# Broadcasting the GLA inverse standard deviation across partitions with a float32r matmul on a hi/lo split instead of an fp32 matmul

A Trainium2 kernel in raw Bass, reviewed for correctness before it was run.

## The reference

~~~python
import jax, jax.numpy as jnp
from jax import lax
import numpy as np
D_MODEL = 1024
BATCH = 1
SEQ = 256
DEPTH = 2
DEC_BATCH = 8
DEC_SEQ = 16
PAST_LEN = 128
CHUNK = 64
H_A = 4
DH_A = 64
H_B = 4
DK_B = 64
DV_B = 128
GATE_RANK = 16
GATE_TAU = 16.0
GLA_BLOCK = 64
H_C = 4
DH_C = 64
H_IDX = 4
D_IDX = 64
TOPK_MAX = 256
D_FF = 2816
SB_BLOCK = 128
DSA_BLOCK = 64
MACARON_W = 0.5
EPS = 1e-6
MIX_WIDTH = H_A * DH_A + H_B * DV_B + H_C * DH_C
IN_COLS = (H_A * DH_A, H_A * DH_A, H_A * DH_A,
           H_B * DK_B, H_B * DK_B, H_B * DV_B, H_B * DV_B, GATE_RANK,
           H_C * DH_C, DH_C, DH_C, H_IDX * D_IDX, D_IDX, H_IDX)
D_IN = sum(IN_COLS)
SPLIT_POINTS = tuple(int(v) for v in np.cumsum(IN_COLS)[:-1])
kernel_name = 'hybrid_stream_encoder_step'
def rms_norm(x, g):
    xf = x.astype(jnp.float32)
    y = xf * lax.rsqrt(jnp.mean(xf * xf, axis=-1, keepdims=True) + EPS)
    return (y * g.astype(jnp.float32)).astype(x.dtype)
def swiglu(h, w_up, w_down):
    gate, up = jnp.split(h @ w_up, 2, axis=-1)
    return (jax.nn.silu(gate) * up) @ w_down
def sweep_query_blocks(fn, qs, qpos, blk):
    B, T = qs[0].shape[:2]
    if T <= blk or T % blk:
        return fn(qs, qpos)
    nb = T // blk
    split = lambda a: jnp.moveaxis(a.reshape(B, nb, blk, *a.shape[2:]), 1, 0)
    out = lax.map(lambda args: fn(args[0], args[1]), (tuple(split(a) for a in qs), qpos.reshape(nb, blk)))
    return jnp.moveaxis(out, 0, 1).reshape(B, T, *out.shape[3:])
def stick_breaking_block(q, qpos, k, v, kpos):
    z = jnp.einsum('bqhd,blhd->bhql', q, k).astype(jnp.float32) * (DH_A ** -0.5)
    mask = kpos[None, :] < qpos[:, None]
    log_beta = jax.nn.log_sigmoid(z)
    log_keep = jnp.where(mask, jax.nn.log_sigmoid(-z), 0.0)
    cum = jnp.cumsum(log_keep, axis=-1)
    log_w = log_beta + cum[..., -1:] - cum
    w = jnp.where(mask, jnp.exp(log_w), 0.0)
    return jnp.einsum('bhql,blhd->bqhd', w.astype(v.dtype), v)
def dsa_block(qs, qpos, k, v, k_idx, kpos, n_sel):
    q, q_idx, w_idx = qs
    admissible = (kpos[None, :] // CHUNK) <= (qpos[:, None] // CHUNK)
    s = jnp.einsum('bqhd,bld->bqhl', q_idx, k_idx).astype(jnp.float32) * (D_IDX ** -0.5)
    score = jnp.einsum('bqh,bqhl->bql', w_idx.astype(jnp.float32), jax.nn.relu(s))
    score = jnp.where(admissible[None], score, -jnp.inf)
    _, idx = lax.top_k(score, n_sel)
    gather = jax.vmap(lambda rows, ids: rows[ids])
    k_sel = gather(k, idx)
    v_sel = gather(v, idx)
    valid = (kpos[idx] // CHUNK) <= (qpos[None, :, None] // CHUNK)
    logits = jnp.einsum('bqhd,bqnd->bqhn', q, k_sel).astype(jnp.float32) * (DH_C ** -0.5)
    logits = jnp.where(valid[:, :, None, :], logits, -jnp.inf)
    p = jax.nn.softmax(logits, axis=-1)
    return jnp.einsum('bqhn,bqnd->bqhd', p.astype(v.dtype), v_sel)
def gla_recurrence(q, k, v, log_a, s0, blk):
    B, T, H, _ = q.shape
    DV = v.shape[-1]
    if T % blk:
        blk = T
    nb = T // blk
    f32 = jnp.float32
    rs = lambda a: jnp.moveaxis(a.astype(f32).reshape(B, nb, blk, *a.shape[2:]), 1, 0)
    tri = jnp.tril(jnp.ones((blk, blk), bool))[None, :, :, None, None]
    def step(S, xs):
        qb, kb, vb, ab = xs
        b = jnp.cumsum(ab, axis=1)
        decay = jnp.exp(jnp.where(tri, b[:, :, None] - b[:, None, :], -jnp.inf))
        att = jnp.einsum('bthd,bshd,btshd->bhts', qb, kb, decay)
        o = jnp.einsum('bhts,bshv->bthv', att, vb) + jnp.einsum('bthd,bhdv->bthv', qb * jnp.exp(b), S)
        b_last = b[:, -1]
        S_new = jnp.exp(b_last)[..., None] * S + jnp.einsum('bshd,bshv->bhdv', kb * jnp.exp(b_last[:, None] - b), vb)
        return S_new, o
    s_fin, o = lax.scan(step, s0.astype(f32), (rs(q), rs(k), rs(v), rs(log_a)))
    return jnp.moveaxis(o, 0, 1).reshape(B, T, H, DV), s_fin.astype(s0.dtype)
def token_mixing(h, past_k_sb, past_v_sb, past_k_dsa, past_v_dsa, past_k_idx, gla_state,
                 w_in, w_gate, b_gate, g_gla, w_out):
    B, T, _ = h.shape
    P = past_k_sb.shape[1]
    (qa, ka, va, qb, kb, vb, rb, gb, qc, kc, vc, qi, ki, wi) = jnp.split(h @ w_in, SPLIT_POINTS, axis=-1)
    heads = lambda a, n: a.reshape(B, T, n, -1)
    kpos = jnp.arange(P + T, dtype=jnp.int32)
    qpos = P + jnp.arange(T, dtype=jnp.int32)
    ka, va = heads(ka, H_A), heads(va, H_A)
    k_all = jnp.concatenate([past_k_sb, ka], axis=1)
    v_all = jnp.concatenate([past_v_sb, va], axis=1)
    o_a = sweep_query_blocks(lambda qs, pos: stick_breaking_block(qs[0], pos, k_all, v_all, kpos),
                             (heads(qa, H_A),), qpos, SB_BLOCK)
    log_a = jax.nn.log_sigmoid((gb @ w_gate + b_gate).astype(jnp.float32)) / GATE_TAU
    o_b, s_new = gla_recurrence(heads(qb, H_B) * (DK_B ** -0.5), heads(kb, H_B), heads(vb, H_B),
                                heads(log_a, H_B), gla_state, GLA_BLOCK)
    o_b = rms_norm(o_b, g_gla.reshape(H_B, DV_B)).reshape(B, T, -1).astype(h.dtype) * jax.nn.silu(rb)
    kc_all = jnp.concatenate([past_k_dsa, kc], axis=1)
    vc_all = jnp.concatenate([past_v_dsa, vc], axis=1)
    ki_all = jnp.concatenate([past_k_idx, ki], axis=1)
    n_sel = min(TOPK_MAX, (P + T) // 4)
    o_c = sweep_query_blocks(lambda qs, pos: dsa_block(qs, pos, kc_all, vc_all, ki_all, kpos, n_sel),
                             (heads(qc, H_C), heads(qi, H_IDX), wi * (H_IDX ** -0.5)), qpos, DSA_BLOCK)
    o = jnp.concatenate([o_a.reshape(B, T, -1), o_b, o_c.reshape(B, T, -1)], axis=-1)
    return o @ w_out, (ka, va, kc, vc, ki, s_new)
def encoder_layer(x, c, past_k_sb, past_v_sb, past_k_dsa, past_v_dsa, past_k_idx, gla_state,
                  w_ada, b_ada, gains, w_f1_in, w_f1_out, w_f2_in, w_f2_out, w_in, w_gate, b_gate, g_gla, w_out):
    mod = jax.nn.silu(c) @ w_ada + b_ada
    sh1, sc1, ga1, sh2, sc2, ga2, sh3, sc3, ga3 = [m[:, None, :] for m in jnp.split(mod, 9, axis=-1)]
    h = rms_norm(x, gains[0]) * (1 + sc1) + sh1
    x = x + MACARON_W * ga1 * rms_norm(swiglu(h, w_f1_in, w_f1_out), gains[1])
    h = rms_norm(x, gains[2]) * (1 + sc2) + sh2
    y, rows = token_mixing(h, past_k_sb, past_v_sb, past_k_dsa, past_v_dsa, past_k_idx, gla_state,
                           w_in, w_gate, b_gate, g_gla, w_out)
    x = x + ga2 * rms_norm(y, gains[3])
    h = rms_norm(x, gains[4]) * (1 + sc3) + sh3
    x = x + MACARON_W * ga3 * rms_norm(swiglu(h, w_f2_in, w_f2_out), gains[5])
    return x, rows
def setup_inputs(seed: int = 0) -> dict:
    key = jax.random.key(seed)
    ks = jax.random.split(key, 24)
    nrm = lambda k, shape, s: jax.random.normal(k, shape, jnp.float32) * s
    return {
        'x_prompt': nrm(ks[0], (BATCH, SEQ, D_MODEL), 1.0),
        'x_sample': nrm(ks[1], (DEC_BATCH, DEC_SEQ, D_MODEL), 1.0),
        'cache_k_sb': nrm(ks[2], (DEPTH, DEC_BATCH, PAST_LEN, H_A, DH_A), 1.0),
        'cache_v_sb': nrm(ks[3], (DEPTH, DEC_BATCH, PAST_LEN, H_A, DH_A), 1.0),
        'cache_k_dsa': nrm(ks[4], (DEPTH, DEC_BATCH, PAST_LEN, DH_C), 1.0),
        'cache_v_dsa': nrm(ks[5], (DEPTH, DEC_BATCH, PAST_LEN, DH_C), 1.0),
        'cache_k_idx': nrm(ks[6], (DEPTH, DEC_BATCH, PAST_LEN, D_IDX), 1.0),
        'state_gla': nrm(ks[7], (DEPTH, DEC_BATCH, H_B, DK_B, DV_B), 0.5),
        'c_prompt': nrm(ks[8], (BATCH, D_MODEL), 1.0),
        'c_sample': nrm(ks[9], (DEC_BATCH, D_MODEL), 1.0),
        'w_ada': nrm(ks[10], (DEPTH, D_MODEL, 9 * D_MODEL), 0.5 * D_MODEL ** -0.5),
        'b_ada': nrm(ks[11], (DEPTH, 9 * D_MODEL), 0.01),
        'norm_gains': 1.0 + nrm(ks[12], (DEPTH, 6, D_MODEL), 0.05),
        'w_ffn1_in': nrm(ks[13], (DEPTH, D_MODEL, 2 * D_FF), D_MODEL ** -0.5),
        'w_ffn1_out': nrm(ks[14], (DEPTH, D_FF, D_MODEL), D_FF ** -0.5),
        'w_ffn2_in': nrm(ks[15], (DEPTH, D_MODEL, 2 * D_FF), D_MODEL ** -0.5),
        'w_ffn2_out': nrm(ks[16], (DEPTH, D_FF, D_MODEL), D_FF ** -0.5),
        'w_in': nrm(ks[17], (DEPTH, D_MODEL, D_IN), D_MODEL ** -0.5),
        'w_gla_gate': nrm(ks[18], (DEPTH, GATE_RANK, H_B * DK_B), GATE_RANK ** -0.5),
        'b_gla_gate': nrm(ks[19], (DEPTH, H_B * DK_B), 0.1),
        'gla_norm': 1.0 + nrm(ks[20], (DEPTH, H_B * DV_B), 0.05),
        'w_out': nrm(ks[21], (DEPTH, MIX_WIDTH, D_MODEL), MIX_WIDTH ** -0.5),
    }
def reference(x_prompt, x_sample, cache_k_sb, cache_v_sb, cache_k_dsa, cache_v_dsa, cache_k_idx, state_gla,
              c_prompt, c_sample, w_ada, b_ada, norm_gains, w_ffn1_in, w_ffn1_out, w_ffn2_in, w_ffn2_out,
              w_in, w_gla_gate, b_gla_gate, gla_norm, w_out):
    bp = x_prompt.shape[0]
    dt = x_prompt.dtype
    empty_past = (jnp.zeros((bp, 0, H_A, DH_A), dt), jnp.zeros((bp, 0, H_A, DH_A), dt),
                  jnp.zeros((bp, 0, DH_C), dt), jnp.zeros((bp, 0, DH_C), dt),
                  jnp.zeros((bp, 0, D_IDX), dt), jnp.zeros((bp, H_B, DK_B, DV_B), state_gla.dtype))
    xp, xs = x_prompt, x_sample
    acc_p, acc_s = [], []
    for l in range(DEPTH):
        w_l = (w_ada[l], b_ada[l], norm_gains[l], w_ffn1_in[l], w_ffn1_out[l], w_ffn2_in[l], w_ffn2_out[l],
               w_in[l], w_gla_gate[l], b_gla_gate[l], gla_norm[l], w_out[l])
        xp, rows_p = encoder_layer(xp, c_prompt, *empty_past, *w_l)
        xs, rows_s = encoder_layer(xs, c_sample, cache_k_sb[l], cache_v_sb[l], cache_k_dsa[l], cache_v_dsa[l],
                                   cache_k_idx[l], state_gla[l], *w_l)
        acc_p.append(rows_p)
        acc_s.append(rows_s)
    field = lambda acc, i: jnp.stack([r[i] for r in acc], axis=0)
    new_k_sb_p, new_v_sb_p = field(acc_p, 0), field(acc_p, 1)
    new_k_dsa_p, new_v_dsa_p, new_k_idx_p = field(acc_p, 2), field(acc_p, 3), field(acc_p, 4)
    new_gla_p = field(acc_p, 5)
    new_k_sb_s, new_v_sb_s = field(acc_s, 0), field(acc_s, 1)
    new_k_dsa_s, new_v_dsa_s, new_k_idx_s = field(acc_s, 2), field(acc_s, 3), field(acc_s, 4)
    new_gla_s = field(acc_s, 5)
    return (xp, xs, new_k_sb_p, new_v_sb_p, new_k_dsa_p, new_v_dsa_p, new_k_idx_p, new_gla_p,
            new_k_sb_s, new_v_sb_s, new_k_dsa_s, new_v_dsa_s, new_k_idx_s, new_gla_s)
_drawn_inputs = setup_inputs
def setup_inputs(seed=0):
    import zlib
    import numpy as np
    out = dict(_drawn_inputs(seed))
    spreads = {}
    factors = {}
    for name, (base, spread) in spreads.items():
        noise = np.random.default_rng([zlib.crc32(name.encode()), seed]).standard_normal(out[name].shape)
        drawn = base * np.exp(spread * noise) if base else spread * noise
        out[name] = __import__('jax').numpy.asarray(drawn.astype(out[name].dtype))
    for name, factor in factors.items():
        out[name] = (out[name] * factor).astype(out[name].dtype)
    return out
~~~

## The kernel before

This version passed the check below.

Parts that the change does not touch are left out, as marked.

~~~python
from contextlib import ExitStack
import concourse.bass as bass
from concourse import mybir
ALU = mybir.AluOpType
ACT = mybir.ActivationFunctionType
F32 = mybir.dt.float32
F32R = mybir.dt.float32r
AX = mybir.AxisListType.X
P = 128
EPS = 1e-6
MACARON_W = 0.5
GATE_TAU = 16.0
NEG_MASKED = -3.0e38
NEG_TAKEN = -3.4e38
TAKEN_BELOW = -3.3e38
LOGIT_OFF = -1.0e30
class Signal:
    def __init__(self, ctx, nc, name, per_layer, step=1, start=0, before=0):
        self.sem = ctx.enter_context(nc.semaphore(name))
        self.per_layer, self.step, self.start, self.before = per_layer, step, start, before
    def credit(self, engine):
        engine.sem_inc(self.sem, self.start)
    def at(self, layer, n):
        return layer * (self.per_layer * self.step) + (n * self.step + (self.start + self.before * self.step))
def encoder_program(nc, T):
    x_prompt, x_sample = T["x_prompt"], T["x_sample"]
    _, SEQ, D = x_prompt.shape
    B, S, _ = x_sample.shape
    DEPTH, _, PAST, HA, DH = T["cache_k_sb"].shape
    HB, DK, DV = T["state_gla"].shape[2:]
    FF = T["w_ffn1_out"].shape[1]
    RANK = T["w_gla_gate"].shape[1]
    NSEQ = 1 + B
    DIN = T["w_in"].shape[2]
    N_SEL_P = SEQ // 4
    N_SEL_S = (PAST + S) // 4
    QSCALE = float(DH) ** -0.5
    NP, NS = SEQ, B * S
    N = NP + NS
    TT = N // P
    KD = D // P
    KF = FF // P
    CH = 64
    LP = 32
    NBP = NP // LP
    NK = PAST + 2 * S
    PAIRS = B // 2
    assert (D, N, NP, NS, PAST, S, B, DH, DV, DK, HA, HB) == (1024, 384, 256, 128, 128, 16, 8, 64, 128, 64, 4, 4)
    C_RB_END = 2304
    C_GB, C_QC, C_KV, C_QI, C_KI = C_RB_END, C_RB_END + RANK, C_RB_END + RANK + 256, C_RB_END + RANK + 384, C_RB_END + RANK + 640
    assert C_KI + 68 == DIN
    QA, KA, VA, QB, KB, VB, RB, QC, QI, KV, KI = 0, 2, 4, 6, 8, 10, 14, 18, 20, 22, 23
    NU = 24
    GB_ROW = 96
    WI_ROW = 64
    WIN_TILES = (KV, QI, QC, QA, KA, VA, QB, KB, VB, VB + 2, RB, RB + 2)
    TM_TILES = [KA, KA + 1, VA, VA + 1, VB, VB + 1, VB + 2, VB + 3, KV, KI]
    TM_KA, TM_VA, TM_VB, TM_KV, TM_KI = 0, 256, 512, 1024, 1152
    TM_W = 128 * len(TM_TILES)
    U_F1IN, U_F1OUT = 0, KF
    U_WIN = U_F1OUT + KF // 2
    U_WOUT = U_WIN + NU // 2
    U_F2IN = U_WOUT + KD // 2
    U_F2OUT = U_F2IN + KF
    UNITS = U_F2OUT + KF // 2
    assert UNITS % 2 == 0
    WOUT_CHUNKS = (6, 0, 2, 4)
    TILES = (2, 0, 1)
    Y_BANK = (2, 0, 4)
    PT_BANK = (0, 1, 2, 3)
    IN_BANK = (4, 2)
    ADA_BANK, ADA_BANK_B = 6, 7
    HEAD = 2
    LOOP_F1 = ((0, 2, 4), (1, 4, 2))
    GAP_F1 = ((6, 7), (6, 7))
    GAP_OUT = 8
# ... lines 77 to 79 left out
    N_MODS = 18
    R0, R1, S0, G0, G1, G2, G3, G4 = range(8)
    TWO = (R0, R1, R0, R1)
    ADA_SLOT = [(R0, R1, S0, G0), (G1, G2, G3, G4)]
# ... lines 84 to 96 left out
    LAST = DEPTH - 1
    with ExitStack() as ctx:
        base = (nc.sbuf_base + 63) // 64 * 64
        cursor = [base]
        def place(name, shape, dt=F32, at=None):
# ... lines 102 to 105 left out
            if at is None:
                at = cursor[0]
                cursor[0] += size
            return nc.alloc_sbuf_tensor_at(name, shape, dt, offset=at)
        x = place("x", [P, TT, D])
        act_hi = place("act_hi", [P, KD, N], F32R)
# ... lines 112 to 117 left out
        stage_at = cursor[0]
        w_ada_sb = [place(f"w_ada_sb{i}", [P, 2, 1024]) for i in range(2)]
        stage_end = cursor[0]
        mod = place("mod", [P, 9, KD, NSEQ])
        silu_cT = place("silu_cT", [P, KD, 32])
        params = place("params", [P, P])
        w_gate_sb = place("w_gate_sb", [P, 256])
        head = w_gate_sb[0:24, 0:P]
        params_t = place("params_t", [P, P + 24])
        ident = place("ident", [P, P])
        stat = place("stat", [P, 8 * TT])
        ones_v = place("ones_v", [P, P])
        causal = place("causal", [P, P])
        gla_mask = place("gla_mask", [P, 2, P])
        restart = place("restart", [P, N])
        spread = place("spread", [P, P])
        sb_mask_c = place("sb_mask_c", [32, 32])
        sb_mask = place("sb_mask", [P, 32])
        own_step = place("own_step", [P, 32])
        head_rows = place("head_rows", [P, P])
        other_seq = place("other_seq", [P, 32])
        parity = place("parity", [P, 2])
        ones_row = place("ones_row", [P, 256])
        mixing_at = cursor[0]
        rstd = place("rstd", [P, N])
        sq = place("sq", [P, 2, N])
        sumsq = place("sumsq", [P, N])
        scaled = place("scaled", [P, N])
        cumdecay = place("cumdecay", [P, 2, N])
        ada_rows = place("ada_rows", [P, 256])
        small = place("small", [P, 64])
        gate_low = [rstd[:], sumsq[:]]
        qa_bd = [t[:, 0:B * 32].rearrange("p (b r) -> p b r", r=32) for t in (rstd, sumsq)]
        snT = sq[:].rearrange("p a n -> p (a n)")[:, 0:PAIRS * P].rearrange("p (i r) -> p i r", r=P)
        arena = cursor[0]
        def overlay(offset):
            at = [arena + offset]
            def put(name, shape, dt=F32):
                size = 4
                for n in shape[1:]:
                    size *= n
                t = nc.alloc_sbuf_tensor_at(name, shape, dt, offset=at[0])
                at[0] += (size + 31) // 32 * 32
                assert at[0] <= nc.sbuf_usable_end, (name, at[0] - nc.sbuf_usable_end)
# ... lines 162 to 179 left out
        put = overlay(KF * N * 4)
        w_ada_slot = [*w_ada_sb, nc.alloc_sbuf_tensor_at("w_ada_s0", [P, 2, 1024], F32, offset=mixing_at), w_ada_g0,
                      *[put(f"w_ada_g{i}", [P, 2, 1024]) for i in (1, 2, 3, 4)]]
        ada_rows_b = nc.alloc_sbuf_tensor_at("ada_rows_b", [P, 256], F32, offset=mixing_at + 8192)
        assert mixing_at + 9216 <= cursor[0] - 4 * 256 - 4 * 64
        own_tok = [spare_tok[:], gate_tok[:, 0, :], gate_tok[:, 1, :]]
        put = overlay(0)
        U = put("U", [P, NU, N])
        TM = put("TM", [P, TT, TM_W])
# ... lines 189 to 191 left out
        tile_at = lambda u: u * N * 4
        k_sb_raw = nc.alloc_sbuf_tensor_at("k_sb_raw", [P, B, 2 * P], F32, offset=stage_at)
        kc_raw = nc.alloc_sbuf_tensor_at("kc_raw", [P, B, 2, DH], F32, offset=stage_at + 8192)
        ki_raw = nc.alloc_sbuf_tensor_at("ki_raw", [P, B, 2, DH], F32, offset=stage_at + 12288)
        assert stage_end - stage_at == 16384
        put = overlay(phase)
# ... lines 198 to 206 left out
        off = put("off", [P, N + NK])
        dsa_at = score_at[0] + 3 * (N + NK) * 4
        dsa_w = put("dsa_w", [P, HA, N])
        put = overlay(dsa_at)
        relu_p = put("relu_p", [P, 2, N])
        relu_s = put("relu_s", [P, PAIRS, NK])
        w_sel = scaled[:, 0:P]
        put = overlay(score_at[0])
        dsa_sw = put("dsa_sw", [P, PAIRS, NK])
        dsa_wT = nc.alloc_sbuf_tensor_at("dsa_wT", [P, HA, N], F32, offset=stage_at + 8192)
        dsa_swT = nc.alloc_sbuf_tensor_at("dsa_swT", [P, PAIRS, P], F32, offset=stage_at + 8192 + HA * N * 4)
        dsa_out = nc.alloc_sbuf_tensor_at("dsa_out", [P, 2, N], F32, offset=stage_at + 8192)
        k_rows = nc.alloc_sbuf_tensor_at("k_rows", [P, 4, 256], F32, offset=stage_at + 8192 + 2 * N * 4)
        gstate = nc.alloc_sbuf_tensor_at("gstate", [P, B, 2, DV], F32, offset=stage_at)
        put = overlay(phase)
        kaT = put("kaT", [P, 2, B, P])
        va_past = put("va_past", [P, B, 2 * P])
        put("apart", [P, 2, B, 32])
        rest = put("rest", [P, HA, N + 2])
        rest_s = put("rest_s", [P, PAIRS, NK + 1])
        last_std = put("last_std", [P, N])
        put = overlay(phase)
        sb_wT = put("sb_wT", [P, HA, N])
        sb_swT = put("sb_swT", [P, PAIRS, P])
        put = overlay(phase + (2 * B * P + B * 2 * P + 2 * B * 32) * 4)
        gstate_new = put("gstate_new", [P, B, 2, DV])
        put = overlay(tile_at(VA))
        keep_s = put("keep_s", [P, PAIRS, NK])
        sample_rows = keep_s[:].rearrange("p i k -> p (i k)")[:, 0:PAIRS * P]
        put = overlay(tile_at(VB))
        keep = put("keep", [P, HA, N])
        put = overlay(tile_at(QA))
        gla_out = put("gla_out", [P, HB, N])
        assert U_WOUT % 2 == 1
        att = nc.alloc_sbuf_tensor_at("att", [P, TT, HB * P], F32, offset=w_split_at[0])
        first_sqs = nc.alloc_sbuf_tensor_at("first_sqs", [P, 2, N], F32, offset=w_split_at[1])
        gla_sqs = [first_sqs[:, 0, :], first_sqs[:, 1, :], kc_dup[:], ki_dup[:]]
        put = overlay(phase - 2 * N * 4)
        k_in = put("k_in", [P, 2, N])
        k_out = U[:, QC:QC + 2, :]
        q_in = U[:, QI:QI + 2, :]
        q_dec = U[:, QB:QB + 4, :].rearrange("p (c e) n -> p c e n", e=2)
        decay = cumdecay
        put = overlay(tile_at(QC))
        states = put("states", [P, NBP, 2, DV])
        ps = ctx.enter_context(nc.psum_tensor("ps", [P, 8, 512], F32))
        def sig(name, per_layer, step=1, start=0, before=0):
            return Signal(ctx, nc, name, per_layer, step, start, before)
        sem = lambda name: ctx.enter_context(nc.semaphore(name))
# ... lines 256 to 324 left out
        bd_ready = sig("bd_ready", 2)
        idx_mm = sig("idx_mm", HA)
        idx_relu = sig("idx_relu", HA)
        idx_summed = sig("idx_summed", HA, start=2)
        idx_s_mm = sig("idx_s_mm", 1)
        idx_s_relu = sig("idx_s_relu", 1)
# ... lines 331 to 340 left out
        dsa_added = sig("dsa_added", 1)
        dsa_tr = sig("dsa_tr", HA + 1)
        dsa_act_copied = sig("dsa_act_copied", 1)
        dsa_dve_copied = sig("dsa_dve_copied", 1)
# ... lines 345 to 376 left out
        gla_std = sig("gla_std", 1)
        gla_inverse = sig("gla_inverse", 1)
        gla_spread = sig("gla_spread", HB)
        gla_copied = sig("gla_copied", HB)
# ... lines 381 to 396 left out
        DSA_PV_BANK, SB_PV_BANK = 5, 2
        GLA_STD_BANK = 6
        DSA_SAMPLE_BANK, SB_SAMPLE_BANK = 4, 1
        SB_TURN_BANK = (2, 3, 0, 1)
        KA_BANK = (2, 3, 0, 1)
        TM_BANK = (2, 3, 0, 2, 3, 0)
# ... lines 403 to 422 left out
        LEFT_SUM, RIGHT_SUM, LEFT_MEAN, Y_STD, Y_RSTD, X_SUM, X_STD, X_RSTD, X_LEFT_SUM, X_LEFT_MEAN = range(10)
        block = ctx.enter_context(nc.Block())
        @block.sync
        def _(sp):
# ... lines 427 to 447 left out
            for l in range(DEPTH):
# ... lines 449 to 493 left out
                for u, chunk in enumerate(WOUT_CHUNKS):
                    slot = (U_WOUT + u) % 2
                    slot_free(U_WOUT + u)
                    for half in range(2):
                        row = (chunk + half) * P
                        sp.dma_start(w_raw[slot][:, half * 1024:(half + 1) * 1024],
                                     T["w_out"][l, row:row + P, :]).then_inc(raw_landed[slot].sem, 16)
                ffn_in(T["w_ffn2_in"], U_F2IN)
                proj_out(T["w_ffn2_out"], U_F2OUT, KF)
# ... lines 503 to 505 left out
            for k, tile in enumerate(TILES):
                dst = T["y_prompt"][0, tile * P:(tile + 1) * P, :] if tile < 2 else T["y_sample"].rearrange("b s d -> (b s) d")
                for ready, cols in ((x_left_ready, slice(0, 512)), (x_ready, slice(512, 1024))):
                    sp.wait_ge(ready.sem, ready.at(LAST, 2 * TT + k + 1))
                    sp.dma_start(dst[:, cols], x[:, tile, cols]).then_inc(y_stored, 16)
            sp.wait_ge(y_stored, 2 * 16 * TT)
        @block.gpsimd
        def _(pool):
            def keep_where(t, pattern, base, channel, compare, fill):
                pool.affine_select(out=t, in_=t, compare_op=compare, fill=fill, base=base,
                                   pattern=pattern, channel_multiplier=channel)
                pool.drain()
            def load_head(layer):
                pool.dma_start(head[0:16, :], T["b_ada"][layer, 0:2 * D].rearrange("(r p) -> r p", p=P)).then_inc(head_landed.sem, 16)
                pool.dma_start(head[16:24, :], T["norm_gains"][layer, 0].rearrange("(r p) -> r p", p=P)).then_inc(head_landed.sem, 16)
            load_head(0)
            pool.memset(ident[:], 0.0)
            pool.drain()
            keep_where(ident[:], [[-1, P]], 0, 1, ALU.not_equal, 1.0)
            pool.sem_inc(ident_ready, 1)
            pool.memset(params[:], 0.0)
            for t, v in ((ones_v, 1.0 / DV), (causal, 0.0), (gla_mask, 1.0),
                         (restart, 1.0), (spread, 0.0), (sb_mask_c, 0.0), (head_rows, 0.0),
                         (other_seq, 0.0), (parity, 1.0), (ones_row, 1.0)):
                pool.memset(t[:], v)
            pool.drain()
            keep_where(causal[:], [[-1, P]], 0, 1, ALU.is_gt, 1.0)
            for kind, length in ((0, LP), (1, S)):
                m = gla_mask[:, kind, :]
                keep_where(m, [[1, P]], 0, -1, ALU.is_ge, 0.0)
            pool.memset(restart[:, 0:NP].rearrange("p (n l) -> p n l", l=LP)[:, :, 0:1], 0.0)
            pool.memset(restart[:, NP:N].rearrange("p (n l) -> p n l", l=S)[:, :, 0:1], 0.0)
            for i in range(PAIRS):
                rows = slice(32 * i, 32 * i + 32)
                for c in range(4):
                    keep_where(spread[rows, :].rearrange("p (b c t) -> p b c t", b=2, c=4)[:, :, c, :],
                               [[-16, 2], [-1, 16]], 0, 1, ALU.not_equal, 1.0)
                keep_where(other_seq[rows, 0:16], [[0, 16]], 15, -1, ALU.is_ge, NEG_MASKED)
                keep_where(other_seq[rows, 16:32], [[0, 16]], -16, 1, ALU.is_ge, NEG_MASKED)
                keep_where(parity[rows, 0:1], [[0, 1]], 15, -1, ALU.is_ge, 0.0)
                keep_where(parity[rows, 1:2], [[0, 1]], -16, 1, ALU.is_ge, 0.0)
            keep_where(sb_mask_c[:], [[-1, 32]], 0, 1, ALU.is_gt, 1.0)
            keep_where(head_rows[WI_ROW:WI_ROW + 4, :].rearrange("p (b h t) -> p b h t", b=2, h=4),
                       [[0, 2], [-1, 4], [0, 16]], 0, 1, ALU.not_equal, 1.0)
            pool.drain()
            for kind, length in ((0, LP), (1, S)):
                m = gla_mask[:, kind, :].rearrange("p (n l) -> p n l", l=length)
                keep_where(m, [[-length, P // length], [0, length]], 0, 1, ALU.is_ge, 0.0)
            pool.affine_select(out=sb_mask_c[:, 0:16], in_=sb_mask_c[:, 0:16], compare_op=ALU.is_ge, fill=1.0,
                               base=15, pattern=[[0, 16]], channel_multiplier=-1)
            pool.drain()
            pool.sem_inc(consts_ready, 1)
            for l in range(DEPTH):
                def pass_gate():
                    pool.sem_inc(pool_gates, 1)
                pool.wait_ge(params_tr.sem, params_tr.at(l, 0))
                pool.wait_ge(gate_mm.sem, gate_mm.at(l, 0))
                pass_gate()
                for dst, src in (
                    (params[0:72, :], T["b_ada"][l].rearrange("(r p) -> r p", p=P)),
                    (params[72:120, :], T["norm_gains"][l].rearrange("g (r p) -> (g r) p", p=P)),
                    (params[120:124, :], T["gla_norm"][l].rearrange("(r p) -> r p", p=P)),
                    (params[124:126, :], T["b_gla_gate"][l].rearrange("(r p) -> r p", p=P)),
# ... lines 569 to 638 left out
                for c, e in ((1, 1), (1, 0), (0, 1), (0, 0)):
                    own = slice(64 * e, 64 * e + 64)
                    pool.tensor_tensor(q_dec[own, c, e, :], q[own, c, :], decay[own, c, :], ALU.mult)
                    pool.drain()
                for c, e in ((1, 1), (1, 0), (0, 1), (0, 0)):
                    other = slice(64 - 64 * e, 128 - 64 * e)
                    ins = pool.memset(q_dec[other, c, e, :], 0.0)
                ins.then_inc(q_dec_ready.sem, 1)
# ... lines 647 to 696 left out
        def _(act):
# ... lines 698 to 726 left out
            for l in range(DEPTH):
# ... lines 728 to 895 left out
                def copy_new_and_values():
                    act.wait_ge(dsa_tr.sem, dsa_tr.at(l, HA + 1))
                    new_weights(7, new_copied)
                    act.wait_ge(pv_mm.sem, pv_mm.at(l, 2))
# ... lines 900 to 904 left out
                def copy_sample_values_and_rows():
# ... lines 906 to 913 left out
                    act.activation(k_rows[:, 2, :], ps[:, 7, 0:256], ACT.Identity, scale=parity[:, 0:1])
                    act.activation(k_rows[:, 3, :], ps[:, 7, 0:256], ACT.Identity, scale=parity[:, 1:2]).then_inc(krow_ready.sem, 1)
                    copy_tm(5)
                def mix_prompts(c):
# ... lines 918 to 982 left out
                act.wait_ge(gla_mean_mm.sem, gla_mean_mm.at(l, 1))
                act.activation(last_std[:], ps[:, GLA_STD_BANK, 0:N], ACT.Sqrt, bias=eps_col).then_inc(gla_std.sem, 1)
                split_hi(U_WOUT + 2, (U_WOUT + 2) % 2)
                for h in range(HB):
# ... lines 987 to 1016 left out
        def _(dve):
# ... lines 1018 to 1071 left out
            for l in range(DEPTH):
# ... lines 1073 to 1130 left out
                def gate_left(nth, k):
                    tile = TILES[k]
                    dve.wait_ge(y_left_squared.sem, y_left_squared.at(l, TT * nth + k + 1))
                    dve.tensor_scalar(st(k, LEFT_MEAN), st(k, LEFT_SUM), EPS, None, ALU.add).then_inc(y_left_mean.sem, 1)
                    dve.tensor_tensor(own_tok[tile][:, 0:512], y_half(tile, 0), gate_tok[:, tile // 2, 0:512], ALU.mult)
                def gate_right(nth, k):
# ... lines 1137 to 1139 left out
                def add_y(nth, k):
# ... lines 1141 to 1144 left out
                    for ready, cols in ((x_left_ready, slice(0, 512)), (x_ready, slice(512, 1024))):
                        dve.scalar_tensor_tensor(out=x[:, tile, cols], in0=own_tok[tile][:, cols], scalar=st(k, Y_RSTD),
                                                 in1=x[:, tile, cols], op0=ALU.mult, op1=ALU.add).then_inc(ready.sem, 1)
                def gate_y(nth, k):
                    gate_left(nth, k)
                    gate_right(nth, k)
                    add_y(nth, k)
                def new_x_mean(nth, k):
                    dve.wait_ge(x_left_squared.sem, x_left_squared.at(l, TT * nth + k + 1))
                    dve.tensor_scalar(st(k, X_LEFT_MEAN), st(k, X_LEFT_SUM), EPS, None, ALU.add).then_inc(x_left_mean.sem, 1)
                def new_x_rstd(nth, k):
                    dve.wait_ge(x_std.sem, x_std.at(l, TT * nth + k + 1))
# ... lines 1157 to 1361 left out
                def read_sample_scores():
                    dve.wait_ge(score_s_mm.sem, score_s_mm.at(l, 1))
                    dve.tensor_copy(score[:, N:N + PAST], ps[:, 7, 0:PAST])
                    dve.tensor_tensor(score[:, N + PAST:N + NK], ps[:, 7, PAST:NK], other_seq[:], ALU.add).then_inc(score_s_read.sem, 1)
                    dve.drain()
                def prompt_logits():
                    for h in range(HA):
                        dve.wait_ge(z_mm.sem, z_mm.at(l, h + 1))
                        ins = dve.tensor_tensor(dsa_w[:, h, :], ps[:, 4 + h, 0:N], off[:, 0:N], ALU.add)
                    ins.then_inc(dsa_added.sem, 1)
                    dve.drain()
# ... lines 1373 to 1380 left out
                def prompt_weights():
# ... lines 1382 to 1387 left out
                    dve.wait_ge(exp_ready.sem, exp_ready.at(l, 1))
                    dve.reciprocal(small[:, 24:32], small[:, 24:32])
                    dve.drain()
                    for t, (a, b) in enumerate(((0, P), (P, N))):
                        ins = dve.tensor_tensor(dsa_w[:, :, a:b], dsa_w[:, :, a:b],
                                                small[:, 24 + 4 * t:28 + 4 * t].unsqueeze(2).broadcast_to([P, HA, b - a]), ALU.mult)
                    ins.then_inc(weights_ready.sem, 4)
                def sample_weights():
                    dve.wait_ge(exp_ready.sem, exp_ready.at(l, 2))
                    dve.reciprocal(small[:, 32:36], small[:, 32:36])
                    dve.drain()
                    dve.tensor_tensor(dsa_sw[:], dsa_sw[:], small[:, 32:36].unsqueeze(2).broadcast_to([P, PAIRS, NK]),
                                      ALU.mult).then_inc(weights_ready.sem, 1)
                def copy_dsa_weights():
                    copy_sb_keys(2)
                    copy_sb_keys(3)
                    dve.wait_ge(dsa_tr.sem, dsa_tr.at(l, HA))
                    dve.tensor_copy(dsa_wT[:, 2:4, :], ps[:, 6:8, 0:N])
                    dve.tensor_copy(dsa_swT[:, 2:4, :], ps[:, 6:8, N:N + P]).then_inc(dsa_dve_copied.sem, 1)
# ... lines 1407 to 1444 left out
                for n in range(NBP):
                    for c in range(2):
# ... lines 1447 to 1449 left out
                        else:
                            end = LP * n + LP - 1
                            ins = dve.scalar_tensor_tensor(out=states[:, n, c, :], in0=states[:, n - 1, c, :],
                                                           scalar=decay[:, c, end:end + 1], in1=kv, op0=ALU.mult, op1=ALU.add)
                    ins.then_inc(states_ready.sem, 1)
                    dve.drain()
                dve.memset(rest[:, :, P:P + 1], 1.0)
                dve.memset(rest[:, :, N + 1:N + 2], 1.0)
                dve.memset(rest_s[:, :, NK:NK + 1], 1.0)
                for h in range(HA):
                    dve.wait_ge(keep_ready.sem, keep_ready.at(l, h + 1))
                    for a in (0, 2 * P):
                        dve.tensor_tensor(keep[:, h, a:a + P], keep[:, h, a:a + P], causal[:], ALU.max)
                    dve.drain()
                    for a, b, at in ((0, P, 0), (P, N, P + 1)):
                        dve.tensor_tensor_scan(rest[:, h, at:at + b - a][:, ::-1], keep[:, h, a:b][:, ::-1], ones_row[:, 0:b - a],
                                               1.0, ALU.mult, ALU.mult)
                    dve.drain()
# ... lines 1468 to 1473 left out
                for i in range(PAIRS):
                    dve.tensor_tensor_scan(rest_s[:, i, 0:NK][:, ::-1], keep_s[:, i, :][:, ::-1], ones_row[:, 0:NK], 1.0, ALU.mult, ALU.mult)
                dve.drain()
                dve.tensor_tensor(keep_s[:], rest_s[:, :, 1:NK + 1], rest_s[:, :, 0:NK], ALU.subtract).then_inc(weights_ready.sem, 1)
# ... lines 1478 to 1480 left out
                                      ALU.subtract).then_inc(gla_lo.sem, 1)
                dve.wait_ge(dsa_hi.sem, dsa_hi.at(l, 1))
                dve.tensor_tensor(act_lo[:, 6:8, :], dsa_out[:], act_hi[:, 6:8, :].bitcast(F32), ALU.subtract).then_inc(dsa_lo.sem, 1)
                mix_low_prompts(0)
                mix_low_prompts(1)
                dve.drain()
                dve.wait_ge(kv_mm.sem, kv_mm.at(l, 2))
                for b in range(B):
                    for c in range(2):
                        end = NP + S * b + S - 1
                        ins = dve.scalar_tensor_tensor(out=gstate_new[:, b, c, :], in0=gstate[:, b, c, :],
                                                       scalar=decay[:, c, end:end + 1],
                                                       in1=ps[:, 4 + b // 2, (b % 2 * 2 + c) * P:(b % 2 * 2 + c + 1) * P],
                                                       op0=ALU.mult, op1=ALU.add)
                ins.then_inc(states_ready.sem, 1)
                dve.wait_ge(sample_rows_mm.sem, sample_rows_mm.at(l, 1))
                dve.tensor_copy(sample_rows, ps[:, 0, :]).then_inc(sample_rows_ready.sem, 1)
                mix_low_samples()
                dve.wait_ge(gla_mean_mm.sem, gla_mean_mm.at(l, 1))
                split_lo(U_WOUT + 1, (U_WOUT + 1) % 2)
                dve.wait_ge(gla_std.sem, gla_std.at(l, 1))
                dve.reciprocal(last_std[:], last_std[:]).then_inc(gla_inverse.sem, 1)
                for h in range(HB):
                    if h == 2:
                        split_lo(U_WOUT + 2, (U_WOUT + 2) % 2)
                    dve.wait_ge(gla_gated.sem, gla_gated.at(l, h + 1))
                    dve.wait_ge(gla_spread.sem, gla_spread.at(l, h + 1))
                    dve.tensor_tensor(gla_out[:, h, :], gla_out[:, h, :], ps[:, 6 + h % 2, 0:N], ALU.mult).then_inc(gla_f32.sem, 1)
                    if h >= 1:
                        gla_low(h - 1)
                gla_low(HB - 1)
                dve.wait_ge(rows_stored.sem, rows_stored.at(l, 10))
                dve.wait_ge(states_stored.sem, states_stored.at(l, 4))
                spread_gate(1)
                split_lo(U_WOUT + 3, (U_WOUT + 3) % 2)
                split_first_lo(U_F2IN)
                dve.wait_ge(gate_read.sem, gate_read.at(l, 4))
                renorm(1)
                split_by_halves(2)
                if l < LAST:
                    def after_first():
                        read_head()
                        add_gap2()
# ... lines 1524 to 1543 left out
        def _(pe):
# ... lines 1545 to 1618 left out
            for l in range(DEPTH):
# ... lines 1620 to 1625 left out
                def high_products_ahead(bank, hi, lo, nth, between):
                    for f in range(KD):
# ... lines 1628 to 1633 left out
                        for half, at in enumerate((0, 1024)):
                            cols = slice(at + f * P, at + f * P + P)
                            pe.matmul(ps[:, bank + half, 0:N], hi[:, cols], a, start=(f == 0), stop=False)
                            pe.matmul(ps[:, bank + half, 0:N], lo[:, cols], a, start=False, stop=False)
# ... lines 1638 to 1654 left out
                def column_tiles(bank, hi, lo, ats, stride, nth, midway=None, between=None):
                    for f in range(KD):
# ... lines 1657 to 1661 left out
                        for half, at in enumerate(ats):
                            cols = slice(at + f * stride, at + f * stride + P)
                            m = three_products(ps[:, bank + half, 0:N], hi[:, cols], lo[:, cols],
                                               act_hi[:, f, :], act_lo[:, f, :], f == 0, f == KD - 1)
# ... lines 1666 to 1813 left out
                BANKS_READ = {7: (tm_copied, 2), 8: (tm_copied, 3), 9: (kt_ready, 6), 10: (kt_ready, 8), 11: (tm_copied, 5)}
# ... lines 1815 to 1879 left out
                def turn_dsa_keys():
                    pe.wait_ge(idx_relu.sem, idx_relu.at(l, HA))
                    pe.wait_ge(k_cache_landed.sem, k_cache_landed.at(l, 5))
                    for g in range(4):
# ... lines 1884 to 1899 left out
                def dsa_prompts():
                    pe.wait_ge(score_s_read.sem, score_s_read.at(l, 1))
                    for h in range(HA):
                        scores_prompt(h, 4 + h, QC, lambda c: kc_dup, z_mm)
                    turn_rows(0, 6)
# ... lines 1905 to 1912 left out
                def turn_dsa_weights():
                    turn_sb_keys(2, 9)
                    turn_sb_keys(3, 9)
                    pe.wait_ge(weights_ready.sem, weights_ready.at(l, 5))
                    for h in range(HA):
                        pe.transpose(ps[:, 4 + h, N:N + P], dsa_sw[:, h, 0:PAST], ident[:])
                        for j in range(3):
# ... lines 1920 to 1942 left out
                def sample_values(bank, swT, v_past, v_new, parts):
# ... lines 1944 to 1948 left out
                    for b in range(B):
                        i, b2 = b // 2, b % 2
                        for c in range(parts):
                            cols = slice(64 * b2 + 32 * c, 64 * b2 + 32 * c + width)
                            out = ps[:, bank, 64 * b + 32 * c:64 * b + 32 * c + width]
                            m = pe.matmul(out, v_past(c, b), swT[:, i, cols], start=False, stop=(b == B - 1), skip_group_check=True)
# ... lines 1955 to 1986 left out
                for kind, tiles in enumerate(((0, 1), (2,))):
                    for t in tiles:
                        for h in range(HB):
                            e, c = h % 2, h // 2
                            rows = slice(64 * e, 64 * e + 64)
                            at = (t % 2 * 2 + c) * P
                            m = pe.matmul(ps[:, 4 + 2 * kind + e, at:at + P], k_in[rows, c, t * P:(t + 1) * P], q_in[rows, c, t * P:(t + 1) * P],
                                          start=True, stop=True)
                    m.then_inc(att_mm.sem, 1)
                def key_values(banks, tile, halves):
                    for half in range(2):
                        for c in range(2):
                            for e in range(2):
                                for g in range(4):
                                    rows = slice(32 * g, 32 * g + 32)
                                    at = (half * 2 + c) * P
                                    m = pe.matmul(ps[64 * e:64 * e + 64, banks + g, at:at + P],
# ... lines 2004 to 2009 left out
                key_values(0, lambda half: half, 0)
                for h in range(HA):
                    if h % 2 == 0:
                        pe.wait_ge(att_ready.sem, att_ready.at(l, h // 2 + 1))
# ... lines 2014 to 2034 left out
                    m.then_inc(att_read.sem, 1)
                pe.wait_ge(states_ready.sem, states_ready.at(l, NBP))
                pe.wait_ge(kt_ready.sem, kt_ready.at(l, 8))
                pe.wait_ge(bd_ready.sem, bd_ready.at(l, 2))
                scores_samples(qa_bd, lambda c, b: kaT[:, c, b, :], lambda c, i: U[:, KA + c, NP + 32 * i:NP + 32 * i + 32]).then_inc(z_mm.sem, 1)
                def add_states(c):
                    for n in range(1, NBP):
                        out = ps[:, 4 + 2 * c, :].rearrange("p (e n) -> p e n", e=2)[:, :, LP * n:LP * n + LP]
                        m = pe.matmul(out, states[:, n - 1, c, :], q_dec[:, c, :, LP * n:LP * n + LP],
                                      start=False, stop=(n == NBP - 1), skip_group_check=True)
                    m.then_inc(gla_mm.sem, 2)
                def sb_prompt_values(c):
                    pe.wait_ge(wt_ready.sem, wt_ready.at(l, 2 * c + 2))
                    prompt_values(sb_wT, SB_PV_BANK, c, lambda t, h: TM[:, t, TM_VA + 64 * h:TM_VA + 64 * h + 64])
                def gla_means():
                    for h in range(HB):
                        rows = slice(32 * h, 32 * h + 32)
                        m = pe.matmul(ps[rows, GLA_STD_BANK, 0:N], ones_v[:, rows], gla_sqs[h], start=True, stop=True)
                    m.then_inc(gla_mean_mm.sem, 1)
                def spread_inverse(h0):
                    for h in range(h0, h0 + 2):
                        row = slice(32 * h, 32 * h + 1)
                        pe.matmul(ps[:, 6 + h % 2, 0:N], ones_row[row, 0:P], last_std[row, :], start=True, stop=True
                                  ).then_inc(gla_spread.sem, 1)
                def past_value_rows():
                    pe.wait_ge(past_turned.sem, past_turned.at(l, 1))
                    pe.wait_ge(v_cache_landed[1].sem, v_cache_landed[1].at(l, 1))
                    for i in range(PAIRS):
                        for b2 in range(2):
                            for c in range(2):
                                at = 64 * b2 + 32 * c
                                m = pe.matmul(ps[at:at + 32, 0, i * P:(i + 1) * P], sb_swT[:, i, at:at + 32],
                                              va_past[:, 2 * i + b2, P * c:P * c + P], start=True, stop=True)
                    m.then_inc(sample_rows_mm.sem, 1)
                def new_values_and_turn():
                    pe.wait_ge(wt_ready.sem, wt_ready.at(l, 5))
                    for c in range(2):
                        new_w = snT.rearrange("p i (b2 r) -> p (i b2) r", b2=2)[:, :, 32 * c:32 * c + 32]
                        out = ps[:, SB_SAMPLE_BANK, :].rearrange("p (b r) -> p b r", b=B)[:, :, 32 * c:32 * c + 32]
                        pe.matmul(out, TM[:, 2, TM_VA + P * c:TM_VA + P * c + P], new_w, start=(c == 0), stop=False,
                                  skip_group_check=True)
                    pe.wait_ge(sample_rows_ready.sem, sample_rows_ready.at(l, 1))
                    for i in range(PAIRS):
                        m = pe.matmul(ps[:, SB_SAMPLE_BANK, i * P:(i + 1) * P], sample_rows[:, i * P:(i + 1) * P], ident[:],
# ... lines 2079 to 2111 left out
                for kc in range(2):
                    for tile in TILES:
                        m = tile_products((U_WOUT + 1) % 2, tile, act_hi, act_lo, WOUT_CHUNKS[1] + kc, kc, False, False)
                        if kc == 0 and tile == TILES[1]:
                            pe.wait_ge(gla_inverse.sem, gla_inverse.at(l, 1))
                            spread_inverse(0)
                        if kc == 1 and tile == TILES[0]:
# ... lines 2119 to 2142 left out
_INS = ['x_prompt', 'x_sample', 'cache_k_sb', 'cache_v_sb', 'cache_k_dsa', 'cache_v_dsa', 'cache_k_idx', 'state_gla',
        'c_prompt', 'c_sample', 'w_ada', 'b_ada', 'norm_gains', 'w_ffn1_in', 'w_ffn1_out', 'w_ffn2_in', 'w_ffn2_out',
        'w_in', 'w_gla_gate', 'b_gla_gate', 'gla_norm', 'w_out']
_OUTS = [('y_prompt', (1, 256, 1024)), ('y_sample', (8, 16, 1024)),
# ... lines 2147 to 2152 left out
def kernel(**inputs):
# ... lines 2154 to 2159 left out
    for name in _INS:
        a = _np.ascontiguousarray(inputs[name])
        arrays[f"in_{name}_dram"] = a
        tensors[name] = nc.dram_tensor(f"in_{name}_dram", a.shape, _mybir.dt.from_np(a.dtype), kind="ExternalInput").ap()
    for name, shape in _OUTS:
        tensors[name] = nc.dram_tensor(f"out_{name}_dram", shape, _mybir.dt.float32, kind="ExternalOutput").ap()
# ... lines 2166 to 2169 left out
~~~

## The change

The GLA output norm needs each head's inverse standard deviation on all 128 partitions, which `spread_inverse` did with a one-row fp32 matmul per head. The change moves that product to float32r. The 32 identical rows of each head are split so that rows 0-15 carry the rounded high part and rows 16-31 carry the remainder. A constant stationary operand of 1/16 then sums them back to `hi + lo` at close to fp32 accuracy. The operands reuse `rstd` and `sumsq` plus a 512-byte constant placed behind `dsa_w`, and a third `parity` column supplies the signs.

~~~diff
--- before.py
+++ after.py
@@ -135,9 +135,9 @@
         sb_mask = place("sb_mask", [P, 32])
         own_step = place("own_step", [P, 32])
         head_rows = place("head_rows", [P, P])
         other_seq = place("other_seq", [P, 32])
-        parity = place("parity", [P, 2])
+        parity = place("parity", [P, 3])
         ones_row = place("ones_row", [P, 256])
         mixing_at = cursor[0]
         rstd = place("rstd", [P, N])
         sq = place("sq", [P, 2, N])
@@ -224,8 +224,11 @@
         put("apart", [P, 2, B, 32])
         rest = put("rest", [P, HA, N + 2])
         rest_s = put("rest_s", [P, PAIRS, NK + 1])
         last_std = put("last_std", [P, N])
+        inverse_hi = nc.alloc_sbuf_tensor_at("inverse_hi", [P, N], F32R, offset=mixing_at)
+        inverse_parts = nc.alloc_sbuf_tensor_at("inverse_parts", [P, N], F32R, offset=mixing_at + 3 * N * 4)
+        sixteenth = nc.alloc_sbuf_tensor_at("sixteenth", [P, P], F32R, offset=dsa_at + HA * N * 4)
         put = overlay(phase)
         sb_wT = put("sb_wT", [P, HA, N])
         sb_swT = put("sb_swT", [P, PAIRS, P])
         put = overlay(phase + (2 * B * P + B * 2 * P + 2 * B * 32) * 4)
@@ -527,8 +530,9 @@
             for t, v in ((ones_v, 1.0 / DV), (causal, 0.0), (gla_mask, 1.0),
                          (restart, 1.0), (spread, 0.0), (sb_mask_c, 0.0), (head_rows, 0.0),
                          (other_seq, 0.0), (parity, 1.0), (ones_row, 1.0)):
                 pool.memset(t[:], v)
+            pool.memset(sixteenth[:].bitcast(F32), 1.0 / 16)
             pool.drain()
             keep_where(causal[:], [[-1, P]], 0, 1, ALU.is_gt, 1.0)
             for kind, length in ((0, LP), (1, S)):
                 m = gla_mask[:, kind, :]
@@ -543,8 +547,9 @@
                 keep_where(other_seq[rows, 0:16], [[0, 16]], 15, -1, ALU.is_ge, NEG_MASKED)
                 keep_where(other_seq[rows, 16:32], [[0, 16]], -16, 1, ALU.is_ge, NEG_MASKED)
                 keep_where(parity[rows, 0:1], [[0, 1]], 15, -1, ALU.is_ge, 0.0)
                 keep_where(parity[rows, 1:2], [[0, 1]], -16, 1, ALU.is_ge, 0.0)
+                keep_where(parity[rows, 2:3], [[0, 1]], 15, -1, ALU.is_ge, -1.0)
             keep_where(sb_mask_c[:], [[-1, 32]], 0, 1, ALU.is_gt, 1.0)
             keep_where(head_rows[WI_ROW:WI_ROW + 4, :].rearrange("p (b h t) -> p b h t", b=2, h=4),
                        [[0, 2], [-1, 4], [0, 16]], 0, 1, ALU.not_equal, 1.0)
             pool.drain()
@@ -1498,9 +1503,15 @@
                 mix_low_samples()
                 dve.wait_ge(gla_mean_mm.sem, gla_mean_mm.at(l, 1))
                 split_lo(U_WOUT + 1, (U_WOUT + 1) % 2)
                 dve.wait_ge(gla_std.sem, gla_std.at(l, 1))
-                dve.reciprocal(last_std[:], last_std[:]).then_inc(gla_inverse.sem, 1)
+                dve.reciprocal(last_std[:], last_std[:])
+                dve.drain()
+                dve.tensor_copy(inverse_hi[:], last_std[:])
+                dve.tensor_scalar(last_std[:], last_std[:], parity[:, 1:2], None, ALU.mult)
+                dve.drain()
+                dve.scalar_tensor_tensor(out=inverse_parts[:], in0=inverse_hi[:].bitcast(F32), scalar=parity[:, 2:3], in1=last_std[:],
+                                         op0=ALU.mult, op1=ALU.add).then_inc(gla_inverse.sem, 1)
                 for h in range(HB):
                     if h == 2:
                         split_lo(U_WOUT + 2, (U_WOUT + 2) % 2)
                     dve.wait_ge(gla_gated.sem, gla_gated.at(l, h + 1))
@@ -2052,10 +2063,10 @@
                         m = pe.matmul(ps[rows, GLA_STD_BANK, 0:N], ones_v[:, rows], gla_sqs[h], start=True, stop=True)
                     m.then_inc(gla_mean_mm.sem, 1)
                 def spread_inverse(h0):
                     for h in range(h0, h0 + 2):
-                        row = slice(32 * h, 32 * h + 1)
-                        pe.matmul(ps[:, 6 + h % 2, 0:N], ones_row[row, 0:P], last_std[row, :], start=True, stop=True
+                        rows = slice(32 * h, 32 * h + 32)
+                        pe.matmul(ps[:, 6 + h % 2, 0:N], sixteenth[rows, :], inverse_parts[rows, :], start=True, stop=True
                                   ).then_inc(gla_spread.sem, 1)
                 def past_value_rows():
                     pe.wait_ge(past_turned.sem, past_turned.at(l, 1))
                     pe.wait_ge(v_cache_landed[1].sem, v_cache_landed[1].at(l, 1))
~~~

## The check

The check is the build for the chip, then a run in the instruction-level simulator with its race detector on. The run must end, and the outputs must be finite and agree with the reference within bounds. The ways it can end:

A. it passes
B. a data race: two accesses to the same memory (SBUF, PSUM or DRAM) that nothing orders, a PSUM bank conflict among them
C. a semaphore race: a wait that different increments can meet, or an increment or clear that is not ordered with a wait and can change what the wait sees
D. deadlock or hang: instructions wait on each other for ever, whether the build finds the cycle, the simulator stops, or the run times out
E. NaN or inf turns up in an output or on the way
F. wrong values: finite, but they differ from the reference by more than the check allows
G. a read of memory that was never written or still holds another tile's data, or an access out of bounds
H. the build refuses the kernel: no space, an operand or instruction that the hardware rules do not allow, or a check of the builder such as low-precision accumulation
I. the chip stops the program with an error

## The review, before the run

**Least trusted place: the address of `sixteenth`.** It is allocated with `nc.alloc_sbuf_tensor_at("sixteenth", ..., offset=dsa_at + HA * N * 4)`, and that call takes an absolute SBUF offset. Its neighbours pass absolute values such as `mixing_at` and `stage_at + 8192`.

`dsa_at` is not absolute. It is handed to `overlay(dsa_at)`, whose body begins `at = [arena + offset]`, and it is built from `score_at[0]`, which also goes through `overlay`. The slot behind `dsa_w` is therefore `arena + dsa_at + HA * N * 4`, and `arena` is missing.

**Where the address lands.**
- U takes 24·1536 = 36864 bytes and TM takes 15360. With two N-wide tiles, `phase` is about 55296.
- The DSA buffers put `dsa_at + 6144` roughly between 75 and 86 KB.
- Read from the bottom of SBUF, x, act_hi and presumably act_lo take 3·12288 = 36864.
- The raw weights (2·8192) and the hi/lo splits (4·8192) then reach about 86016, where the stage buffers begin.
- A base of 0 or 16 KB still leaves the constant inside the weight buffers. Some of these declarations are hidden, so the exact buffer is inferred.

**What follows from the overlap.**
- Start-up: Pool runs `pool.memset(sixteenth[:].bitcast(F32), 1.0 / 16)` among the constants. The first weight unit is loaded and split by SP, ACT and DVE, which have no evident reason to wait for `consts_ready`. Two writers then touch the same bytes with nothing between them.
- In the mix: U_WOUT is odd, so unit U_WOUT+2 uses slot 1. ACT issues `split_hi(U_WOUT + 2, ...)` straight after `gla_std`. DVE issues `split_lo(U_WOUT + 2, ...)` at `h == 2`, after waiting for only two spreads. PE reads `sixteenth` in the second `spread_inverse` without ordering against that write, and a slot-1 high part collides with the first call too.
- If the bytes lie in slot 0, the writes around the read are ordered, but the read returns weights instead of 1/16. On a chip, GLA outputs would then be finite and wrong.
- A raw weight buffer would put a DMA against the memset.

No code refills `sixteenth` for layer 1, so the constant cannot survive the weight stream even if timing spares start-up.

**The split arithmetic is right.**
- `parity[:, 1]` is 0 on rows 0-15 of each quadrant and 1 on rows 16-31. The new column is 1 and then -1.
- `inverse_parts` is therefore `hi` on the first 16 rows and `std_inv - hi` on the rest. Times 1/16 over 32 rows this gives `hi + lo`.
- `gla_means` writes 32 equal rows per head through `ones_v[:, rows]`, so every row used is initialised.

**The reuse of rstd and sumsq looks sound.**
- `mixing_at + 3 * N * 4` is `sumsq`, after `rstd` (N) and `sq` (2N).
- Their earlier PE use, `qa_bd` in `scores_samples`, precedes `gla_means` on PE. DVE writes only after `gla_std`, which follows `gla_mean_mm`.
- `w_ada_s0` also covers these bytes. Its reload gate is hidden, so a smaller race risk remains there.

**Same-engine order.** Drains separate the reciprocal from the copy and the scaling from the final combine. The copy and the in-place multiply form a write after a read on DVE.

**Semaphores.** `gla_inverse` still rises once per layer and moves to the last instruction. `gla_spread` still rises HB times. No count changed, so no deadlock appears.

**Shapes and build.**
- Rows start at 0/32/64/96, K is 32, the output is [128, 384] fp32 in one bank, and both operands are float32r.
- `parity` growing from 8 to 12 bytes is harmless.
- Filling a float32r operand through an F32 bitcast is the one build doubt. The value 1/16 is exact.

Chances: A 7%, B 66%, C 1%, D 1%, E 2%, F 14%, G 2%, H 6%, I 1%.
Forecast: B.

## The result

The version failed with a data race.

~~~text
RaceCondition: Single-core race (core 0)
WRITE(w_hi1_55) without proper synchronization with prior op WRITE(sixteenth_137) which is Pool instruction #21, but this WRITE is only synchronized with Pool instructions through #9.
Prior Instruction I-673 :  PL Memset out=[dt.float32@sixteenth_137_set:[[128, 128], [1, 128]]] mode=Const constant=1031798784 
Current Instruction I-1315 : ACT Activation wait:S[unit_used]>=2 out=[dt.float32r@w_hi1_55_set:[[2048, 128], [1, 2048]]] in=[dt.float32@w_raw1_53_set:[[2048, 128], [1, 2048]], 0, 1, 0] func=ActivationFunctionType.Copy  update:S[hi_ready]++1
~~~

## The repair

A later version passed the same check. Against the failing version:

~~~diff
--- before.py
+++ after.py
@@ -221,19 +221,19 @@
         put = overlay(phase)
         kaT = put("kaT", [P, 2, B, P])
         va_past = put("va_past", [P, B, 2 * P])
         put("apart", [P, 2, B, 32])
         rest = put("rest", [P, HA, N + 2])
         rest_s = put("rest_s", [P, PAIRS, NK + 1])
         last_std = put("last_std", [P, N])
         inverse_hi = nc.alloc_sbuf_tensor_at("inverse_hi", [P, N], F32R, offset=mixing_at)
         inverse_parts = nc.alloc_sbuf_tensor_at("inverse_parts", [P, N], F32R, offset=mixing_at + 3 * N * 4)
-        sixteenth = nc.alloc_sbuf_tensor_at("sixteenth", [P, P], F32R, offset=dsa_at + HA * N * 4)
+        sixteenth = nc.alloc_sbuf_tensor_at("sixteenth", [P, P], F32R, offset=arena + dsa_at + HA * N * 4)
         put = overlay(phase)
         sb_wT = put("sb_wT", [P, HA, N])
         sb_swT = put("sb_swT", [P, PAIRS, P])
         put = overlay(phase + (2 * B * P + B * 2 * P + 2 * B * 32) * 4)
         gstate_new = put("gstate_new", [P, B, 2, DV])
         put = overlay(tile_at(VA))
         keep_s = put("keep_s", [P, PAIRS, NK])
         sample_rows = keep_s[:].rearrange("p i k -> p (i k)")[:, 0:PAIRS * P]
         put = overlay(tile_at(VB))
~~~

## Why

**The fault is one address.** The change allocates the constant with `sixteenth = nc.alloc_sbuf_tensor_at("sixteenth", [P, P], F32R, offset=dsa_at + HA * N * 4)`. That call takes an absolute SBUF offset: `inverse_hi` on the lines above it passes `mixing_at`, which is `cursor[0]` itself.

`dsa_at` is not absolute. It is passed to `overlay(dsa_at)`, and `overlay` begins with `at = [arena + offset]`. `dsa_at` therefore counts from `arena`. With `arena` missing, the 512 bytes per partition land that much too low, among the buffers placed early. The message names the victim: `w_hi1`, the high half of the slot-1 weight split.

**How the message comes about.**
- The prior write is the Pool memset with `constant=1031798784`. That is 0x3D800000, the fp32 pattern of 1/16, so it is the added line `pool.memset(sixteenth[:].bitcast(F32), 1.0 / 16)`.
- The current write is ACT copying `w_raw1` into all 2048 elements per partition of `w_hi1`. It waits on `unit_used`, which by its name tracks the weight stream and not Pool's constants.
- The checker knows ACT to be ordered after Pool only through #9, and the memset is #21.
- In the printed Pool code, the memset of `sixteenth` is the twelfth call after `pool.sem_inc(ident_ready, 1)`: `params`, ten constants, then this one. 21 − 9 is also 12. This fits ACT's last ordering with Pool being `ident_ready`, well before `consts_ready`. ACT's own wait is in lines left out, so that reading is inferred.

No order was ever intended between those two instructions, because their buffers were meant to be distinct.

**The repair** changes only the offset, to `arena + dsa_at + HA * N * 4`. The constant then sits `HA * N * 4` = 6144 bytes above the start of the region given to `overlay(dsa_at)`. The `relu_p` and `relu_s` tiles laid there take 3072 + 2560 = 5632 bytes and stop short of it. This cures the fault: the two tensors no longer share bytes, so nothing needs ordering.

A wait on `consts_ready` before ACT's split would only have silenced the start-up report (not run). Pool fills the constant once, before `for l in range(DEPTH)`. Later slot-1 splits write `w_hi1` again, so the overlapped bytes would no longer hold 1/16 by the time `spread_inverse` read them.

**Not part of the fault.** The repair leaves untouched the third `parity` column, the DVE hi/lo split, the reuse of `mixing_at` for `inverse_hi` and `inverse_parts`, the float32r matmul over 32 rows and the semaphores. The repaired version passed with all of them.

**Not settled.** The values of `arena`, `phase` and `score_at` depend on lines left out, so the exact overlap, whole or partial, is not shown. Nor is it shown which weight unit the reported ACT instruction split. The failing run stopped at this race, so the outputs it would have produced are not run.

## On a chip

Yes, it would do harm (not run): the code has two engines writing the same bytes, and the Trainium skill's page "Trainium Architecture — The Big Picture" says engines run in parallel and that unsynchronised access to the same memory is a real hazard. Whichever write came first, slot-1 splits keep overwriting the overlapped part of the constant before `spread_inverse` reads it, so the GLA outputs would be scaled by wrong values. If the memset came second, part of that slot-1 unit's high half would become 1/16 as well.

## The review in hindsight

The review was right, in both letter and cause. The deciding step was to ask what the offset is measured from: it set `alloc_sbuf_tensor_at`, which takes an absolute offset, against `overlay`, whose body adds `arena`, and concluded that "`arena` is missing". The repair adds exactly that term.

Its size estimate then put the constant inside the weight buffers. Its start-up bullet named the missing order: the first weight unit is split by engines with "no evident reason to wait for `consts_ready`". The run reported one such pair of engines, Pool's memset against ACT's split. The review left the exact buffer open and marked it as inferred, which the left-out declarations justify.

Two lesser suspicions are closed, as far as this check goes, by the repaired version passing with those lines unchanged: the reload of `w_ada_s0` over the reused `rstd` and `sumsq` bytes, and the fill of a float32r tensor through an F32 bitcast. The mid-layer collisions it described between `split_hi`, `split_lo` and PE's read do not appear in the failing run's report.

## What to carry to other kernels

When a change places a buffer by a hand-computed offset, find the origin of every term. An offset relative to an arena, passed to an allocator that takes absolute addresses, can build cleanly and land in somebody else's buffer. When a race report names two tensors that should have nothing to do with each other, compare their addresses before adding a wait: ordering the writes does not stop one from destroying the other. For a constant filled once before the layer loop, check that nothing in the loop writes over its bytes.
